# A change to a kernel

A Trainium2 kernel in raw Bass. Each change is traced through the code before it is run; then its result is given, and at the end why.

## The inputs

From the reference program:

~~~python
D_MODEL = 1024
BATCH = 1
SEQ = 1024
DEPTH = 1
DEC_BATCH = 8
DEC_SEQ = 4
PAST_LEN = 8192
PAGE_SIZE = 128
HEAD_DIM = 64
N_HEADS = 8
D_ATTN = N_HEADS * HEAD_DIM
D_CONV = D_MODEL - D_ATTN
CONV_WIDTH = 3
WINDOWS = (128, 512, 2048)
DILATIONS = (1, 4, 16)
MAX_WINDOW = max(WINDOWS)
Q_BLOCK = 128
D_IN = 3 * D_ATTN + 3 * D_CONV
D_FF = -(-8 * D_MODEL // (3 * 256)) * 256
RMS_EPS = 1e-6
ATTN_SCALE = HEAD_DIM ** -0.5
NEG_INF = -1e30
kernel_name = "hymba_longnet_shortconv_step"
_drawn_inputs = setup_inputs
def setup_inputs(seed: int = 0) -> dict:
    key = jax.random.key(seed)
    ks = jax.random.split(key, 16)
    f32 = jnp.float32
    n_buf = min(MAX_WINDOW, PAST_LEN)
    def nrm(k, shape, scale):
        return jax.random.normal(k, shape, f32) * scale
    return {
        'x_prompt': nrm(ks[0], (BATCH, SEQ, D_MODEL), 1.0),
        'x_sample': nrm(ks[1], (DEC_BATCH, DEC_SEQ, D_MODEL), 1.0),
        'state_attn_k': nrm(ks[2], (DEPTH, DEC_BATCH, n_buf, N_HEADS, HEAD_DIM), 1.0),
        'state_attn_v': nrm(ks[3], (DEPTH, DEC_BATCH, n_buf, N_HEADS, HEAD_DIM), 1.0),
        'state_conv': nrm(ks[4], (DEPTH, DEC_BATCH, CONV_WIDTH - 1, D_CONV), 1.0),
        'norm_mix_g': 1.0 + nrm(ks[5], (DEPTH, D_MODEL), 0.01),
        'w_in': nrm(ks[6], (DEPTH, D_MODEL, D_IN), D_MODEL ** -0.5),
        'w_conv': nrm(ks[7], (DEPTH, CONV_WIDTH, D_CONV), CONV_WIDTH ** -0.5),
        'w_out': nrm(ks[8], (DEPTH, D_ATTN + D_CONV, D_MODEL), (D_ATTN + D_CONV) ** -0.5),
        'norm_ffn_g': 1.0 + nrm(ks[9], (DEPTH, D_MODEL), 0.01),
        'w_gate': nrm(ks[10], (DEPTH, D_MODEL, D_FF), D_MODEL ** -0.5),
        'w_up': nrm(ks[11], (DEPTH, D_MODEL, D_FF), D_MODEL ** -0.5),
        'w_down': nrm(ks[12], (DEPTH, D_FF, D_MODEL), D_FF ** -0.5),
        'norm_final_g': 1.0 + nrm(ks[13], (D_MODEL,), 0.01),
    }
def setup_inputs(seed=0):
    import zlib
    import numpy as np
    out = dict(_drawn_inputs(seed))
    spreads = {}
    factors = {'norm_mix_g': 3.827,
     'norm_ffn_g': 39.864,
     'norm_final_g': 30.028,
     'state_attn_k': 2.942,
     'state_attn_v': 3.572}
    for name, (base, spread) in spreads.items():
        noise = np.random.default_rng([zlib.crc32(name.encode()), seed]).standard_normal(out[name].shape)
        drawn = base * np.exp(spread * noise) if base else spread * noise
        out[name] = __import__('jax').numpy.asarray(drawn.astype(out[name].dtype))
    for name, factor in factors.items():
        out[name] = (out[name] * factor).astype(out[name].dtype)
    return out
~~~

## The kernel

This version passes the check below. Parts that the changes do not touch are left out, as marked.

~~~python
from contextlib import ExitStack
import numpy as np
import concourse.bass as bass
from concourse import mybir
F32 = mybir.dt.float32
F32R = mybir.dt.float32r
I32 = mybir.dt.int32
I16 = mybir.dt.int16
ALU = mybir.AluOpType
ACT = mybir.ActivationFunctionType
AX = mybir.AxisListType
P = 128
D = 1024
KT = D // P
# ... lines 15 to 17 left out
TOK = PROMPT + SAMP
NC = 3
CH = TOK // NC
# ... lines 21 to 48 left out
def build(nc, xT, w, gains, taps, conv_state, state_k, state_v, yT, kT, v_out, conv_tail):
    with ExitStack() as ctx:
        def sb(name, shape, dt=F32):
            return ctx.enter_context(nc.sbuf_tensor(name, shape, dt))
        def sem(name):
            return ctx.enter_context(nc.semaphore(name))
# ... lines 55 to 69 left out
        out32 = sb("out32", [P, 4, CH])
# ... lines 71 to 75 left out
        g_sb = sb("g_sb", [P, 3, KT])
# ... lines 77 to 97 left out
        res = resid[:, :].rearrange("p (k t) -> p k t", k=KT)
# ... lines 99 to 102 left out
        sq6 = [sq[i // NC][:, CH * (i % NC):CH * (i % NC) + CH] for i in range(6)]
# ... lines 104 to 113 left out
        bias_h = [[work[:, 0:1024], work[:, TOK:TOK + 1024]],
                  [out32[:, :, :].rearrange("p a t -> p (a t)")[:, 0:1024], work[:, 2 * TOK:2 * TOK + 1024]]]
# ... lines 116 to 120 left out
        s_row = out32[:, :, :].rearrange("p a t -> p (a t)")[:, 0:ROW]
        o_b = resid[:, 0:512]
        stack = [resid[:, 5376:8448], late[:, 1, 4:8, :].rearrange("p k t -> p (k t)")[:, 0:3072]]
        st_q = [s[:, 0:1024] for s in stack]
        st_k = [s[:, 1024:2048] for s in stack]
        st_v = [s[:, 2048:3072].rearrange("p (k e) -> p k e", k=KT) for s in stack]
        late_p = late[:, 0, 4:8, :].rearrange("p k t -> p (k t)")
        p_turn = [[v_buf[:, b, :].rearrange("p (k t) -> p k t", k=KT) for b in range(2)],
                  [late_p[:, 2048 * b:2048 * b + 2048].rearrange("p (k t) -> p k t", k=KT) for b in range(2)]]
        recip = [[q_blk[:, t, 4 * h:4 * h + 4, :].rearrange("p b x -> p (b x)") for h in range(2)] for t in range(4)]
        o_mixed = [s_turn[:, 4 + 2 * b:6 + 2 * b, :].rearrange("p a t -> p (a t)") for b in range(2)]
        def prow(t, h):
            i = t % KT
            n = P * (i + 1)
            if i == 0:
                return out32[:, :, :].rearrange("p a t -> p (a t)")[:, 1024 + P * h:1024 + P * h + P]
            if i == 1:
                return s_turn[:, 2 * h:2 * h + 2, :].rearrange("p a t -> p (a t)")
            base, room = ((3840, 768), (0, 896), (1792, 1024))[(i - 2) % 3]
            return resid[:, base + room * h:base + room * h + n]
        ps = ctx.enter_context(nc.psum_tensor("ps", [P, 8, 512], F32))
        q_d = nc.dram_tensor("q_d", [4, P, TOK], F32).ap()
        consts_in, part_in = sem("consts_in"), sem("part_in")
        x_in = [sem(f"x_in{k}") for k in range(KT)]
        w_in = [sem(f"w_in{i}") for i in range(STAGE)]
        rows_stored = [sem(f"rows_stored{i}") for i in range(OUT_RING)]
        k_ld, v_ld = [sem("k_ld0"), sem("k_ld1")], [sem("v_ld0"), sem("v_ld1")]
        qk_in, v_in = [sem("qk_in0"), sem("qk_in1")], [sem("v_in0"), sem("v_in1")]
        x2_in = [sem(f"x2_in{k}") for k in range(KT)]
        y_out = sem("y_out")
        made = sem("made")
        w_split, part_split = sem("w_split"), sem("part_split")
        pool_chain = sem("pool_chain")
# ... lines 154 to 159 stand in the diff
        s_scored, s_turned, s_pv, s_chan = sem("s_scored"), sem("s_turned"), sem("s_pv"), sem("s_chan")
        scored, turned, pv_done = sem("scored"), sem("turned"), sem("pv_done")
        sq_done, root, hi_done = sem("sq_done"), sem("root"), sem("hi_done")
        row_copied, val_copied, h_copied, conv_hi = sem("row_copied"), sem("val_copied"), sem("h_copied"), sem("conv_hi")
        s_exped, s_copied = sem("s_exped"), sem("s_copied")
        exped, act_copied, mix_hi, v_kept = sem("exped"), sem("act_copied"), sem("mix_hi"), sem("v_kept")
        h_sq, silu_done, hid_hi = sem("h_sq"), sem("silu_done"), sem("hid_hi")
        dve_chain = sem("dve_chain")
        mean_sq, y_done, lo_done = sem("mean_sq"), sem("y_done"), sem("lo_done")
        kept, own_put = sem("kept"), sem("own_put")
        c_used, b_used, tail_done = sem("c_used"), sem("b_used"), sem("tail_done")
        s_biased, s_weighed, s_kept, s_mixed = sem("s_biased"), sem("s_weighed"), sem("s_kept"), sem("s_mixed")
        biased, rec_done = sem("biased"), sem("rec_done")
        dve_copied, mixed, mix_lo = sem("dve_copied"), sem("mixed"), sem("mix_lo")
        h_done, h_ss = sem("h_done"), sem("h_ss")
        last_cols, last_mean, last_root, last_rec, last_diag, last_spread = (
            sem(n) for n in ("last_cols", "last_mean", "last_root", "last_rec", "last_diag", "last_spread"))
        hidden, hid_lo, added = sem("hidden"), sem("hid_lo"), sem("added")
        block = ctx.enter_context(nc.Block())
        def norm_slot(i):
            return out32[:, 2 + i % 2, :]
        def cols(c):
            return slice(CH * c, CH * (c + 1))
        def fill_tiles(f):
            t, h, k0, nk = FILLS[f]
            if h == 2:
                return o_mixed[(t // 2 - 1) % 2], ps[:, 4 + f % 3, 0:256]
            return (p_turn[h][t // 2 % 2][:, k0:k0 + nk, P * (t % 2):P * (t % 2) + P],
                    ps[:, 4 + f % 3, 0:P * nk].rearrange("p (k t) -> p k t", k=nk))
        @block.sync
        def _(sp):
            def unit(u, slot=None):
                if slot is not None or u >= STAGE:
                    sp.wait_ge(w_split, 2 * (u - STAGE) + 2)
                s = u % STAGE if slot is None else slot
                sp.dma_start(w_stage[:, s, :], w[u]).then_inc(w_in[s], 16)
            sp.dma_start(g_sb[:, :, :], gains).then_inc(x_in[0], 16)
            sp.dma_start(res[:, 0, :], xT[:, 0, :]).then_inc(x_in[0], 16)
            sp.dma_start(w_stage[:, 0, 0:256], w[0][:, 0:256]).then_inc(part_in, 16)
            sp.dma_start(res[:, 1, :], xT[:, 1, :]).then_inc(x_in[1], 16)
            sp.dma_start(w_stage[:, 0, 256:1024], w[0][:, 256:1024]).then_inc(w_in[0], 16)
            for k in range(2, KT):
                sp.dma_start(res[:, k, :], xT[:, k, :]).then_inc(x_in[k], 16)
            sp.dma_start(taps_sb[:, :, :], taps).then_inc(consts_in, 16)
            sp.dma_start(cst_sb[:, :, :, :], conv_state).then_inc(consts_in, 16)
            for u in range(1, 4):
                unit(u)
            def load_keys(m):
                b, hp = divmod(m, 4)
                if m >= 2:
                    sp.wait_ge(s_scored, m - 1)
                sp.dma_start(k_ring[m % 2][:, :, SAMP * (1 - b):SAMP * (1 - b) + KEYS],
                             state_k[hp, :, 4 * b:4 * b + 4, :]).then_inc(k_ld[m % 2], 16)
            def load_values(n):
                b, i = divmod(n, KBLK)
                if n >= 2:
                    sp.wait_ge(s_pv, n - 1)
                sp.dma_start(v_ring[n % 2], state_v[i, :, 4 * b:4 * b + 4, :]).then_inc(v_ld[n % 2], 16)
            for u in range(QK_UNITS):
                for j in range(NC * u, NC * u + NC):
                    n, c = QK_ORDER[j]
                    sp.wait_ge(row_copied, j + 1)
                    sp.dma_start((q_d[n] if n < 4 else kT[n - 4])[:, cols(c)],
                                 out32[:, j % OUT_RING, :]).then_inc(rows_stored[j % OUT_RING], 16)
                for n in {5: (9, 10), 6: (11, 12), 7: (13,)}.get(u, (u + 4,)):
                    unit(n)
                if u in FIRST_KEYS_BEHIND:
                    sp.wait_ge(raw_lo, KT)
                    sp.wait_ge(sq_done, KT)
                    load_keys(FIRST_KEYS_BEHIND.index(u))
            for i in range(V_JOBS):
                j, (tt, vb) = QK_JOBS + i, divmod(i, 2)
                m = P if tt < VT - 1 else SAMP
                sp.wait_ge(val_copied, i + 1)
                sp.dma_start(v_out[tt * P:tt * P + m, 256 * vb:256 * vb + 256],
                             out32[0:m, j % OUT_RING, 0:256]).then_inc(rows_stored[j % OUT_RING], 16)
# ... lines 236 to 240 left out
            sp.wait_ge(job_done, QK_JOBS + V_JOBS)
# ... lines 242 to 264 left out
                    load_values(13)
            unit(25)
            def load_queries_keys(g):
                sp.dma_start(st_q[g % 2], q_d[g, :, 0:PROMPT]).then_inc(qk_in[g % 2], 16)
                sp.dma_start(st_k[g % 2], kT[g, :, 0:PROMPT]).then_inc(qk_in[g % 2], 16)
            def load_pair_values(g):
                sp.dma_start(st_v[g % 2], v_out[0:PROMPT, P * g:P * g + P].rearrange("(k p) n -> p k n", p=P)
                             ).then_inc(v_in[g % 2], 16)
            for s in range(OUT_RING):
                sp.wait_ge(rows_stored[s], 16 * ROWS_STORED[s])
            sp.wait_ge(s_scored, 8)
            sp.wait_ge(s_biased, 2)
            load_queries_keys(0)
            load_pair_values(0)
            unit(26)
            sp.wait_ge(job_done, IN_JOBS)
            load_queries_keys(1)
            load_pair_values(1)
            for g in (2, 3):
                unit(25 + g)
                sp.wait_ge(scored, KT * (g - 1))
                load_queries_keys(g)
                sp.wait_ge(pv_done, 4 * (g - 1))
                load_pair_values(g)
            sp.wait_ge(turned, fills_through(STEPS))
            for k in range(KT):
                sp.dma_start(res[:, k, :], xT[:, k, :]).then_inc(x2_in[k], 16)
            for u in range(OUT0 + 3 + STAGE, 37):
                unit(u)
            with sp.Fori(0, 10) as it:
                for s in range(6):
                    unit(6 * it + 37 + s, (37 + s) % STAGE)
# ... lines 297 to 303 stand in the diff
            sp.wait_ge(y_out, 16 * (NC * KT + 1))
        @block.gpsimd
        def _(pool):
            chain = Chain(pool, pool_chain)
            chain(pool.memset(ident[:, :], 0.0))
            pool.memset(ones[:, :], 1.0).then_inc(made, 1)
            chain(pool.affine_select(out=ident[:, :], in_=ident[:, :], compare_op=ALU.not_equal, fill=1.0,
                                     base=0, pattern=[[-1, P]], channel_multiplier=1))
            def split(u, slot, stage, arrived, released, hi=None, lo=None):
                pool.wait_ge(w_in[stage], arrived)
                if released is not None:
                    pool.wait_ge(job_done, released)
                    pool.tensor_tensor(gate_cell[:, 0:1], ones[:, 0:1], ones[:, 0:1], ALU.mult)
                hi, lo = (w_hi[:, slot, :], w_lo[:, slot, :]) if hi is None else (hi, lo)
                pool.tensor_copy(hi, w_stage[:, stage, :]).then_inc(w_split, 1)
                pool.wait_ge(w_split, 2 * u + 1)
                pool.tensor_tensor(lo, w_stage[:, stage, :], f32(hi), ALU.subtract).then_inc(w_split, 1)
            def straight(u):
                if QK_UNITS < u < CONV0:
                    split(u, None, u % STAGE, 16 * (u // STAGE + 1), None, v_hi[u - QK_UNITS], v_lo[u - QK_UNITS])
                    return
                if u in (FFN0 + 3, UNITS - 1):
                    split(u, None, u % STAGE, 16 * (u // STAGE + 1), None, last_hi, last_lo)
                    return
                before = FFN0 if u == FFN0 + 6 else u - 2 * RING if CONV0 <= u < CONV0 + 2 else u - RING
                if u == CONV0 + 2:
                    before = QK_UNITS
                split(u, u % RING, u % STAGE, 16 * (u // STAGE + 1), jobs_through(before) if u >= RING else None)
            pool.wait_ge(part_in, 16)
            pool.tensor_copy(w_hi[:, 0, 0:256], w_stage[:, 0, 0:256]).then_inc(part_split, 1)
            pool.wait_ge(part_split, 1)
            pool.tensor_tensor(w_lo[:, 0, 0:256], w_stage[:, 0, 0:256], f32(w_hi[:, 0, 0:256]), ALU.subtract
# ... lines 336 to 358 left out
            def spread_reciprocals(t):
# ... lines 360 to 364 left out
                for h in range(2):
                    x = 2 * (t % 4) + h
                    pool.tensor_scalar(recip[t % 4][h], ident[:, :], row_rec[:, x:x + 1], None, ALU.mult).then_inc(spread, 1)
# ... lines 368 to 381 left out
                    straight(OUT0 + 1)
                if t == 2 * KT:
                    straight(OUT0 + 2)
            for u in range(STEPS // 2 - 3, STEPS // 2):
                mixed_low(u)
            def hidden_low(it, u):
                g, half = lows_behind(u)
                if g is None:
                    return
                for i in range(NC * half, NC * half + NC):
                    f, c = divmod(i, NC)
                    pool.wait_ge(hid_hi, 12 * it + 6 * g + i + 1)
                    pool.tensor_tensor(pair_lo[:, 2 * (g % 2) + f, cols(c)], silu[:, f, cols(c)],
                                       f32(pair_hi[:, 2 * (g % 2) + f, cols(c)]), ALU.subtract).then_inc(hid_lo, 1)
            pool.wait_ge(pv_done, STEPS // 2)
            for u in range(OUT0 + 3, FFN0 + 16):
                if u == FFN0 + 1:
                    pool.wait_ge(lo_done, KT)
                straight(u)
                hidden_low(0, u)
            with pool.Fori(0, 4) as it:
                for s in range(12):
                    u = FFN0 + 16 + s
                    split(12 * it + u, u % RING, u % STAGE, 96 * it + 16 * (u // STAGE + 1),
                          72 * it + jobs_through(u - RING))
                    hidden_low(it, u)
            straight(UNITS - 2)
            hidden_low(0, UNITS - 2)
            straight(UNITS - 1)
            for j, (n, c) in enumerate(LAST_ORDER[:-2]):
                pool.wait_ge(h_sq, NC * KT + j + 1)
                if n == 0:
                    pool.tensor_copy(ssum[:, cols(c)], sq6[j % 6]).then_inc(last_ss, 1)
# ... lines 415 to 420 stand in the diff
                pe.wait_ge(w_split, 2 * u + 2)
            def three_pass(out, unit_slot, k, wcols, rhs_hi, rhs_lo, first, last):
                w = (last_hi, last_lo) if unit_slot is None else (w_hi[:, unit_slot], w_lo[:, unit_slot])
                hi, lo = w[0][:, wcols], w[1][:, wcols]
                pe.matmul(out, hi, rhs_hi, start=first, stop=False)
                pe.matmul(out, hi, rhs_lo, start=False, stop=False)
                return pe.matmul(out, lo, rhs_hi, start=False, stop=last)
            def tile_job(bank, c, slot, lows=None):
                for k in range(KT):
                    if lows is not None:
                        pe.wait_ge(lo_done, lows + k + 1)
                    mm = three_pass(ps[:, bank, 0:CH], slot, k, slice(P * k, P * k + P),
                                    act_hi[:, k, cols(c)], act_lo[:, k, cols(c)], k == 0, k == KT - 1)
                mm.then_inc(job_done, 1)
            pe.wait_ge(made, 1)
            pe.wait_ge(part_split, 2)
            for k in range(KT):
                if k == 2:
                    unit_ready(0)
                pe.wait_ge(raw_lo, k + 1)
                for c in range(NC):
                    mm = three_pass(ps[:, IN_BANK + c, 0:CH], 0, k, slice(P * k, P * k + P),
                                    act_hi[:, k, cols(c)], act_lo[:, k, cols(c)], k == 0, k == KT - 1)
                    if k == KT - 1:
                        mm.then_inc(job_done, 1)
            def first_sum(c):
                if c < 2:
                    pe.wait_ge(sq_added, KT - 1)
                else:
                    pe.wait_ge(mean_sq, 1)
                pe.matmul(ps[:, c % 2, 0:CH], ones[:, :], ssum[:, cols(c)], start=True, stop=True).then_inc(ss_done, 1)
            def column_sums():
                pe.wait_ge(mean_sq, 2)
# ... lines 454 to 587 left out
            def out_job(j):
# ... lines 589 to 597 left out
                for i, k in enumerate((4, 5, 6, 7, 0, 1, 2, 3)):
# ... lines 599 to 601 left out
                    mm = three_pass(ps[:, j % OUT_BANKS, 0:CH], (OUT0 + n) % RING, k, slice(P * k, P * k + P),
                                    hi[:, k % 4, cols(c)], lo[:, k % 4, cols(c)], i == 0, i == KT - 1)
# ... lines 604 to 612 left out
            def last_conv_part(x):
                for k in (2 * x, 2 * x + 1):
                    mm = three_pass(ps[:, conv_bank(CONV_JOBS - 1), 0:CH], (CONV_UNITS - 1) % RING, k,
                                    slice(P * k, P * k + P), act_hi[:, k, cols(NC - 1)], act_lo[:, k, cols(NC - 1)],
# ... lines 617 to 679 left out
            def last_columns(c):
                pe.wait_ge(last_ss, KT * c + KT)
                for x, o in enumerate(LAST_TILES):
                    mm = pe.matmul(ps[:, c, x:x + 1], ssum[:, CH * c + o:CH * c + o + P], ones[:, 0:1],
                                   start=True, stop=True)
                mm.then_inc(last_cols, 1)
            def keep_busy(times):
                pe.wait_ge(y_done, NC * KT + KT)
                for _ in range(times):
                    pe.matmul(ps[:, 0, 0:P], ones[:, :], ones[:, :], start=True, stop=True)
            def final_columns():
# ... lines 691 to 693 left out
                for x, o in enumerate(LAST_TILES):
                    pe.matmul(ps[:, 2 + x, 0:1], ssum[:, CH * c + o:CH * c + o + P], ones[:, 0:1], start=True, stop=False)
# ... lines 696 to 704 left out
            def last_rows(c, bank):
                pe.wait_ge(last_diag, 3 * c + 3)
                for x, o in enumerate(LAST_TILES):
                    mm = pe.matmul(ps[:, bank, o:o + P], ones[:, :], s_turn[:, (3 * c + x) % 8, :], start=True, stop=True)
                mm.then_inc(last_spread, 1)
            def sum_of_squares(c):
# ... lines 711 to 714 left out
                pe.matmul(ps[:, bank, 0:CH], ones[:, :], ssum[:, cols(c)], start=True, stop=True).then_inc(ss_all, 1)
# ... lines 716 to 735 left out
                        elif it == 0 and g == 1:
                            pe.wait_ge(hidden, FIRST_GATES.index((n, c)) + 1)
                        else:
                            pe.wait_ge(hidden, 12 * it + 6 * (g - 1) + 3 * n + c + 1)
                        tile_job(3 * (n % 2) + c, c, u % RING)
            def down(it, g, last=False):
                u0 = UNITS - 2 if last else FFN0 + 6 * (g + 1) + 2
                unit_ready(u0 + 1 if last else 12 * it + u0 + 1)
                pe.wait_ge(hid_lo, 12 * it + 6 * g + 6)
                if not last:
                    pe.wait_ge(hidden, 12 * it + 6 * (g + 1) + 1)
                for i in range(NC * KT):
                    n, c = LAST_ORDER[i] if last else divmod(i, NC)
                    if last and i >= LAST_RING:
                        pe.wait_ge(h_done, NC * KT + i - LAST_RING + 1)
                    elif last and last_bank(i) == 6:
                        pe.wait_ge(added, NC * KT * (GROUPS - 1))
                    elif not last and i >= 2:
                        pe.wait_ge(added, 48 * it + 24 * g + i - 1)
                    for f in range(2):
                        hi, lo = (last_hi, last_lo) if last and f else (w_hi[:, (u0 + f) % RING], w_lo[:, (u0 + f) % RING])
                        hi, lo = hi[:, P * n:P * n + P], lo[:, P * n:P * n + P]
                        out = ps[:, last_bank(i) if last else 6 + i % 2, 0:CH]
                        x_hi, x_lo = (t[:, 2 * (g % 2) + f, cols(c)] for t in (pair_hi, pair_lo))
                        pe.matmul(out, hi, x_hi, start=(f == 0), stop=False)
                        pe.matmul(out, hi, x_lo, start=False, stop=False)
                        mm = pe.matmul(out, lo, x_hi, start=False, stop=(f == 1))
                    mm.then_inc(job_done, 1)
                    if last and i in LAST_COLUMNS_BEHIND:
                        last_columns(LAST_COLUMNS_BEHIND.index(i))
                    if last and i in LAST_ROWS_BEHIND:
                        c = LAST_ROWS_BEHIND.index(i)
                        last_rows(c, c)
# ... lines 769 to 774 stand in the diff
                    gate_up(it, g)
                    down(it, g - 1)
            down(5, 0, last=True)
        @block.scalar
        def _(act):
            def copy(out, in_):
                return act.activation(out, in_, ACT.Copy)
            def take_root(which, c):
                act.wait_ge(mean_sq, NC * which + c + 1)
                r = rstd if which else r_in
                act.activation(r[:, cols(c)], r[:, cols(c)], ACT.Sqrt).then_inc(root, 1)
            def normal_hi(c, ks=range(KT)):
                for k in ks:
                    i = KT * c + k
                    act.wait_ge(y_done, i + 1)
                    copy(act_hi[:, k, cols(c)], norm_slot(i)).then_inc(hi_done, 1)
            def raw_high(k):
                act.wait_ge(x_in[k], 16 if k else 32)
                act.activation(act_hi[:, k, :], res[:, k, :], ACT.Copy, scale=g_sb[:, 0, k:k + 1]).then_inc(raw_hi, 1)
            def raw_square(k):
                if k >= 3:
                    act.wait_ge(sq_added, k - 2)
                act.activation(sq[k % 2] if k else ssum, res[:, k, :], ACT.Square).then_inc(sq_done, 1)
            for k in range(KT):
                raw_high(k)
            raw_square(0)
            act.wait_ge(w_in[1], 16)
            act.wait_ge(w_split, 2)
            copy(w_hi[:, 1, :], w_stage[:, 1, :]).then_inc(w_split, 1)
            for k in range(1, KT):
                raw_square(k)
            for c in range(NC):
                take_root(0, c)
# ... lines 808 to 810 left out
            for j in range(QK_JOBS, QK_JOBS + V_JOBS):
# ... lines 812 to 820 left out
                if tt == VT - 1:
                    act.activation(v_s[:, 256 * vb:256 * vb + 256], src, ACT.Copy, scale=r).then_inc(v_kept, 1)
                act.activation(out32[0:m, j % OUT_RING, 0:256], src, ACT.Copy, scale=r).then_inc(val_copied, 1)
            def sample_exp(b):
                act.wait_ge(s_biased, b + 1)
                act.activation(s_row, s_row, ACT.Exp, scale=-1.0, bias=s_neg[:, b:b + 1],
# ... lines 827 to 844 left out
            def exponential(t, h):
                x = 2 * (t % 4) + h
                act.wait_ge(biased, 2 * t + h + 1)
                act.activation(prow(t, h), prow(t, h), ACT.Exp, scale=-1.0, bias=row_neg[:, x:x + 1],
# ... lines 849 to 879 left out
            def square(which, j):
# ... lines 881 to 889 left out
                act.activation(sq6[j % 6] if which else ps[:, OUT_BANKS, 0:CH], res[:, n, cols(c)], ACT.Square
                               ).then_inc(h_sq, 1)
            def first_silu():
                for i, (f, c) in enumerate(FIRST_GATES):
                    act.wait_ge(job_done, OUT_JOB0 + 24 + FIRST_JOBS.index((f, c)) + 1)
                    yield act.activation(silu[:, f, cols(c)], ps[:, 3 * f + c, 0:CH], ACT.Silu).then_inc(silu_done, 1)
# ... lines 896 to 918 left out
            def gates(it, g, first=False):
                job = 72 * it + FFN_JOB0 + 36 * g
                if first:
                    for _ in first_silus:
                        pass
                for i in range(0 if first else 6):
                    f, c = divmod(i, NC)
                    act.wait_ge(job_done, job + i + 1)
                    act.wait_ge(hid_lo, 12 * it + 6 * (g - 1) + i + 1)
                    act.activation(silu[:, f, cols(c)], ps[:, 3 * f + c, 0:CH], ACT.Silu).then_inc(silu_done, 1)
                for i in range(6):
                    f, c = divmod(i, NC)
                    act.wait_ge(hidden, FIRST_GATES.index((f, c)) + 1 if first else 12 * it + 6 * g + i + 1)
                    if not first:
                        act.wait_ge(job_done, job)
                    copy(pair_hi[:, 2 * (g % 2) + f, cols(c)], silu[:, f, cols(c)]).then_inc(hid_hi, 1)
            def last_roots(c):
                act.wait_ge(last_mean, c + 1)
                act.activation(r_last[:, 3 * c:3 * c + 3], r_last[:, 3 * c:3 * c + 3], ACT.Sqrt).then_inc(last_root, 1)
            def last_diagonals(c):
                act.wait_ge(last_rec, c + 1)
                for x in range(3 if c < NC - 1 else 2):
                    act.activation(s_turn[:, (3 * c + x) % 8, :], ident[:, :], ACT.Copy,
                                   scale=r_last[:, 3 * c + x:3 * c + x + 1]).then_inc(last_diag, 1)
            gates(0, 0, first=True)
            with act.Fori(0, 5) as it:
                for g in (1, 2):
                    gates(it, g)
            act.activation(r_last[:, 3 * NC - 1:3 * NC], ones[:, 0:1], ACT.Sqrt)
            for j in range(NC * KT):
                square(1, j)
                if j in LAST_COLUMNS_BEHIND:
                    last_roots(LAST_COLUMNS_BEHIND.index(j))
                if j - 1 in LAST_COLUMNS_BEHIND:
# ... lines 953 to 958 stand in the diff
            def count_steps(out, age, age_n, n_i, a, b, scale):
                yield chain(dve.tensor_scalar(n_i, age_n, 3, None, ALU.bitwise_and))
                yield chain(dve.tensor_scalar(b, n_i, 0.0, None, ALU.is_equal))
                yield chain(dve.scalar_tensor_tensor(a, age, 512.0, b, ALU.is_le, ALU.mult))
                yield chain(dve.scalar_tensor_tensor(a, age, 128.0, a, ALU.is_le, ALU.add))
                yield chain(dve.tensor_scalar(n_i, age_n, 15, None, ALU.bitwise_and))
                yield chain(dve.tensor_scalar(b, n_i, 0.0, None, ALU.is_equal))
                yield chain(dve.scalar_tensor_tensor(b, age, 2048.0, b, ALU.is_le, ALU.mult))
                yield chain(dve.tensor_tensor(a, a, b, ALU.add))
                yield chain(dve.scalar_tensor_tensor(a, age, 0.0, a, ALU.is_ge, ALU.mult))
                yield chain(dve.tensor_scalar(b, a, 0.0, MASKED * scale, ALU.is_equal, ALU.mult))
                yield chain(dve.tensor_scalar(out, a, 2.0, LN2 * scale, ALU.is_equal, ALU.mult))
                yield chain(dve.tensor_tensor(out, out, b, ALU.add))
                yield chain(dve.tensor_scalar(b, a, 3.0, LN3 * scale, ALU.is_equal, ALU.mult))
                yield chain(dve.tensor_tensor(out, out, b, ALU.add))
            def row_constants():
                chain(dve.tensor_scalar(row_i[:, 1:2], row_i[:, 0:1], 3, None, ALU.arith_shift_right))
                chain(dve.tensor_scalar(row_i[:, 2:3], row_i[:, 1:2], 3, None, ALU.bitwise_and))
                chain(dve.tensor_scalar(row_i[:, 3:4], row_i[:, 0:1], 7, None, ALU.bitwise_and))
                chain(dve.tensor_copy(row_f[:, 1:4], row_i[:, 1:4]))
                chain(dve.tensor_scalar(slope_i[:, :], row_f[:, 3:4], -2.0 ** 23, 129 * 2.0 ** 23, ALU.mult, ALU.add))
                chain(dve.tensor_scalar(slope_n[:, :], slope_i[:, :].bitcast(F32), -1.0, None, ALU.mult))
                chain(dve.tensor_scalar(head_mask[:, :, :], head_i, row_f[:, 3:4], None, ALU.is_equal))
                chain(dve.tensor_scalar(sel_t[:, :], col_i[:, :], row_f[:, 1:2], None, ALU.is_equal))
            def key_steps():
                token, turn = row_f[:, 1:2], row_f[:, 2:3]
                own = key_age.rearrange("p (n k) -> p n k", k=SAMP)[:, 0:30:29, :]
                ok = key_a.rearrange("p (n k) -> p n k", k=SAMP)[:, 0:30:29, :]
                yield chain(dve.tensor_scalar(key_age[:, SAMP:SAMP + KEYS], key_i[:, :], turn, None, ALU.add))
                yield chain(dve.tensor_scalar(own, own_i[:, :, :], token, None, ALU.add))
                yield chain(dve.tensor_scalar(ok, own, turn, None, ALU.is_le))
                yield chain(dve.scalar_tensor_tensor(own, own, 1.0, ok, ALU.add, ALU.mult))
# ... lines 991 to 993 left out
                yield chain(dve.scalar_tensor_tensor(key_bias, key_age, slope_n[:, 0:1], key_bias, ALU.mult, ALU.add))
# ... lines 995 to 998 left out
            def mean_square(which, c):
# ... lines 1000 to 1004 left out
                dve.tensor_scalar((rstd if which else r_in)[:, cols(c)], ps[:, bank, 0:CH], 1.0 / D, EPS, ALU.mult, ALU.add).then_inc(mean_sq, 1)
            def inverse_root(c):
                dve.wait_ge(root, NC + c + 1)
                chain(dve.reciprocal(rstd[:, cols(c)], rstd[:, cols(c)]))
            def normals(c, ks):
                def low(i):
                    k = i % KT
                    dve.wait_ge(hi_done, i + 1)
                    dve.tensor_tensor(act_lo[:, k, cols(c)], norm_slot(i), f32(act_hi[:, k, cols(c)]),
                                      ALU.subtract).then_inc(lo_done, 1)
                for k in ks:
# ... lines 1016 to 1018 left out
                    dve.scalar_tensor_tensor(norm_slot(i), res[:, k, cols(c)], g_sb[:, 1, k:k + 1], rstd[:, cols(c)],
                                             ALU.mult, ALU.mult).then_inc(y_done, 1)
# ... lines 1021 to 1024 left out
            def raw_low(k):
                dve.wait_ge(raw_hi, k + 1)
                dve.scalar_tensor_tensor(act_lo[:, k, :], res[:, k, :], g_sb[:, 0, k:k + 1], f32(act_hi[:, k, :]),
                                         ALU.mult, ALU.subtract).then_inc(raw_lo, 1)
# ... lines 1029 to 1033 left out
            def first_rstd(c):
                dve.wait_ge(root, c + 1)
                chain(dve.reciprocal(r_in[:, cols(c)], r_in[:, cols(c)]))
            def column_rstd():
                dve.wait_ge(col_root, 1)
                dve.reciprocal(r_col[:, :], r_col[:, :]).then_inc(col_rec, 1)
                chain(dve.tensor_tensor(r_in2, r_in, r_in, ALU.mult))
# ... lines 1041 to 1056 left out
            def row_out(j):
# ... lines 1058 to 1060 left out
                dve.tensor_tensor(out32[:, j % OUT_RING, :], ps[:, IN_BANK + j % 6, 0:CH], r_in[:, cols(QK_ORDER[j][1])],
                                  ALU.mult).then_inc(row_copied, 1)
# ... lines 1063 to 1065 left out
            dve.tensor_scalar(r_col[:, 0:VT - 1], ps[:, 1, 0:VT - 1], 1.0 / D, EPS, ALU.mult, ALU.add)
            dve.tensor_scalar(r_col[0:SAMP, VT - 1:VT], ps[0:SAMP, 1, VT - 1:VT], 1.0 / D, EPS, ALU.mult, ALU.add
# ... lines 1068 to 1077 left out
            for j in range(QK_JOBS + V_JOBS):
# ... lines 1079 to 1084 left out
                src = out32[:, j % OUT_RING, :]
                if j < QK_JOBS and QK_ORDER[j][1] == NC - 1:
# ... lines 1087 to 1089 left out
                    if n < 4:
                        for hh in range(2):
                            r = slice(HD * hh, HD * hh + HD)
                            dve.tensor_copy(q_blk[r, n, :, :].rearrange("p b (t h) -> p b t h", t=NT)[:, :, :, 2 * n + hh],
                                            src[r, CH - SAMP:CH].rearrange("p (b t) -> p b t", b=NB)).then_inc(kept, 1)
                    else:
                        dve.tensor_copy(k_s[:, n - 4, :], src[:, CH - SAMP:CH]).then_inc(kept, 1)
# ... lines 1097 to 1118 left out
            def sample_weighed(b):
# ... lines 1120 to 1122 left out
                dve.scalar_tensor_tensor(o_b, ps[:, 2, :], s_rec[:, b:b + 1],
                                         head_mask[:, :, :].rearrange("p h d -> p (h d)"), ALU.mult,
                                         ALU.mult).then_inc(s_weighed, 1)
# ... lines 1126 to 1129 left out
            def conv_gated(p):
                for c in range(NC):
                    cj = 9 * p + c
                    dve.wait_ge(job_done, QK_JOBS + V_JOBS + cj + 1)
                    dve.tensor_tensor(h_c[:, cols(c)], ps[:, conv_bank(cj), 0:CH], r_in2[:, cols(c)],
                                      ALU.mult).then_inc(h_copied, 1)
                for c in range(NC):
# ... lines 1137 to 1139 left out
                    gate = ps[:, conv_bank(cj), 0:CH]
                    if c < NC - 1:
                        dve.tensor_tensor(u_c[:, 2 + CH * c:2 + CH * c + CH], gate, h_c[:, cols(c)],
                                          ALU.mult).then_inc(c_used, 1)
                    else:
                        n = CH - SAMP
                        chain(dve.tensor_tensor(u_c[:, 2 + CH * c:2 + PROMPT], gate[:, 0:n], h_c[:, CH * c:PROMPT], ALU.mult))
                        dve.tensor_tensor(u_s[:, :, 2:6], gate[:, n:CH].rearrange("p (b t) -> p b t", b=NB),
                                          h_c[:, PROMPT:].rearrange("p (b t) -> p b t", b=NB),
                                          ALU.mult).then_inc(c_used, 1)
                chain(dve.tensor_copy(u_s[:, :, 0:2], cst_sb[:, p, :, :]))
                dve.wait_ge(c_used, NC * p + NC)
            def conv_taps(p):
# ... lines 1153 to 1155 left out
                for k in range(3):
                    w_k = taps_sb[:, p, k:k + 1]
                    for acc, u in ((acc_c[:, 0:PROMPT], u_c[:, k:k + PROMPT]), (acc_s, u_s[:, :, k:k + NT])):
                        if k == 0:
                            chain(dve.tensor_scalar(acc, u, w_k, None, ALU.mult))
                        else:
                            chain(dve.scalar_tensor_tensor(acc, u, w_k, acc, ALU.mult, ALU.add))
                chain(dve.tensor_tensor(acc_c, acc_c, r_in, ALU.mult))
# ... lines 1164 to 1166 left out
            def conv_out(p, c):
                cj = 9 * p + 2 * NC + c
                dve.wait_ge(job_done, QK_JOBS + V_JOBS + cj + 1)
                dve.tensor_tensor(acc_c[:, cols(c)], ps[:, conv_bank(cj), 0:CH], acc_c[:, cols(c)],
                                  ALU.mult).then_inc(b_used, 1)
            def head_bias(g, h):
                chain(dve.scalar_tensor_tensor(bias_h[h][g % 2], age_i[:, :], -8.0 * SLOPE[2 * g + h], count8,
                                               ALU.mult, ALU.add))
# ... lines 1175 to 1193 left out
            def mixed_out(u):
                dve.wait_ge(pv_done, u + 1)
                dve.wait_ge(act_copied, copies(rec_fill(u))[1])
                dve.tensor_tensor(o_mixed[u % 2], ps[:, 7, 0:256], o_mixed[u % 2], ALU.mult).then_inc(mixed, 1)
# ... lines 1198 to 1262 left out
            def add_product(which, j):
# ... lines 1264 to 1268 left out
                dve.tensor_tensor(res[:, n, cols(c)], ps[:, bank, 0:CH], res[:, n, cols(c)],
                                  ALU.add).then_inc(h_done, 1)
            def add_squares(j):
                n, c = OUT_ORDER[j]
                dve.wait_ge(h_sq, j + 1)
                if n == 0:
                    dve.tensor_copy(ssum[:, cols(c)], ps[:, OUT_BANKS, 0:CH]).then_inc(h_ss, 1)
                else:
                    dve.wait_ge(h_ss, OUT_ORDER.index((n - 1, c)) + 1)
                    dve.tensor_tensor(ssum[:, cols(c)], ps[:, OUT_BANKS, 0:CH], ssum[:, cols(c)], ALU.add).then_inc(h_ss, 1)
# ... lines 1279 to 1305 left out
            def hidden_of(it, g, first=False):
                for i in range(6):
# ... lines 1308 to 1311 left out
                    dve.tensor_tensor(silu[:, f, cols(c)], ps[:, 3 * f + c, 0:CH], silu[:, f, cols(c)],
                                      ALU.mult).then_inc(hidden, 1)
            hidden_of(0, 0, first=True)
            with dve.Fori(0, 5) as it:
                for g in (1, 2):
                    hidden_of(it, g)
                    for i in range(NC * KT):
                        n, c = divmod(i, NC)
                        dve.wait_ge(job_done, 72 * it + FFN_JOB0 + 36 * g + 12 + i + 1)
                        dve.tensor_tensor(res[:, n, cols(c)], ps[:, 6 + i % 2, 0:CH], res[:, n, cols(c)],
                                          ALU.add).then_inc(added, 1)
            def last_means(c):
                dve.wait_ge(last_cols, c + 1)
                sums = ps[:, c, 0:3] if c < NC - 1 else ps[:, 2:5, 0]
                dve.tensor_scalar(r_last[:, 3 * c:3 * c + 3], sums, 1.0 / D, EPS, ALU.mult, ALU.add
                                  ).then_inc(last_mean, 1)
            def last_reciprocals(c):
                dve.wait_ge(last_root, c + 1)
                dve.reciprocal(r_last[:, 3 * c:3 * c + 3], r_last[:, 3 * c:3 * c + 3]).then_inc(last_rec, 1)
                if c == NC - 1:
                    dve.wait_ge(last_rec, c + 1)
                    dve.tensor_scalar(s_turn[:, (3 * c + 2) % 8, :], ident[:, :], r_last[:, 3 * c + 2:3 * c + 3], None,
                                      ALU.mult).then_inc(last_diag, 1)
            def last_normals(c, ks):
                dve.wait_ge(last_spread, c + 1)
                for k in ks:
                    dve.scalar_tensor_tensor(res[:, k, cols(c)], res[:, k, cols(c)], g_sb[:, 2, k:k + 1],
                                             ps[:, c, 0:CH], ALU.mult, ALU.mult).then_inc(y_done, 1)
            for j in range(NC * KT):
                add_product(1, j)
                for c in range(2):
                    if j == LAST_COLUMNS_BEHIND[c]:
                        last_means(c)
                    if j == LAST_COLUMNS_BEHIND[c] + 1:
                        last_reciprocals(c)
                if LAST_ROWS_BEHIND[0] <= j < LAST_ROWS_BEHIND[0] + KT:
                    last_normals(0, [j - LAST_ROWS_BEHIND[0]])
                if j == LAST_ROWS_BEHIND[1] + 1:
                    last_normals(1, [0])
            last_normals(1, range(1, 4))
            last_means(2)
# ... lines 1353 to 1359 stand in the diff
    def __call__(self, ins):
        ins.then_inc(self.sem, 1)
        self.n += 1
        self.eng.wait_ge(self.sem, self.base + self.n)
    def loop(self, it, per, turns):
        self.base, self.per, self.turns = it * per, per, turns
        return self.n
    def end(self, start):
        assert self.n - start == self.per, (self.n - start, self.per)
        self.base, self.n = 0, start + self.per * self.turns
QK_ORDER = [(n, c) for n in range(QK_UNITS) for c in range(NC)]
OUT_ORDER = [(n, c) for c in range(NC) for n in (0, 1)] + [(n, c) for n in range(2, OUT_UNITS - 3) for c in range(NC)] + [
    (n, c) for c in range(NC) for n in range(OUT_UNITS - 3, OUT_UNITS)]
LAST_ORDER = [(n, c) for c in range(NC) for n in range(KT)]
FIRST_GATES = [(f, c) for c in range(NC) for f in range(2)]
FIRST_JOBS = [(n, c) for c in range(NC) for n in range(4)]
H_ORDERS = [OUT_ORDER, LAST_ORDER]
CONV_RING = 5
OUT_RING = 4
IN_BANK = 2
STEPS = 4 * KT
FIRST_KEYS_BEHIND = [1, 2]
SCORES_BEHIND = [0, 1, 4, 7]
LATE_SCORES_BEHIND = [4, 4, 9, 12]
VALUES_BEHIND = [3, 5, 7, 9, 10, 11, 13]
LATE_VALUES_BEHIND = [19, 20, 21, 22, 23, 25, 26]
OUT_JOB0 = IN_JOBS
FFN_JOB0 = OUT_JOB0 + 24 + 12 - 36
LAST_JOB0 = OUT_JOB0 + 24 + 12 + 36 * (GROUPS - 1)
BIAS_BEHIND = [6, 7, 11, 12, 19, 20]
OUT_BANKS = 5
SUMS_BEHIND = [18, 22]
LAST_COLUMNS_BEHIND = [10, 18]
# ... lines 1393 to 1398 stand in the diff
    return max(j for j, (n, cc) in enumerate(OUT_ORDER) if cc == c) + 1
def jobs_through(u):
    if u < QK_UNITS:
        return QK_ORDER.index((u, NC - 1)) + 1
    if u < CONV0:
        return QK_JOBS + V_JOBS
    if u < OUT0:
        return QK_JOBS + V_JOBS + NC * (u - CONV0 + 1)
    if u < FFN0:
        return IN_JOBS + OUT_ORDER.index((u - OUT0, NC - 1)) + 1
    if u < FFN0 + 4:
        return IN_JOBS + len(OUT_ORDER) + FIRST_JOBS.index((u - FFN0, NC - 1)) + 1
    g, s = divmod(u - FFN0 - 4, 6)
    base = OUT_JOB0 + 24 + 12 + 36 * g
    return base + (NC * (s + 1) if s < 4 else 36)
def lows_behind(u):
    if u in (FFN0 + 5, FFN0 + 6):
        return 0, u - FFN0 - 5
    g, s = divmod(u - FFN0 - 3, 6)
    return (g, s) if g >= 1 and s < 2 else (None, None)
def conv_bank(cj):
    return {CONV_JOBS - 2: 3, CONV_JOBS - 1: 7}.get(cj, 3 + cj % CONV_RING)
def conv_before(cj):
    return max(b for b in range(-CONV_RING, cj) if conv_bank(b) == conv_bank(cj))
def kept_through(j):
    return sum((2 if n < 4 else 1) for n, c in QK_ORDER[:j + 1] if c == NC - 1)
ROWS_STORED = [len(range(s, QK_JOBS + V_JOBS, OUT_RING)) for s in range(OUT_RING)]
def fills():
    out = []
    for t in range(STEPS):
        i = t % KT
        out += [(t, h, 0, min(i + 1, 4)) for h in range(2)]
# ... lines 1431 to 1509 left out
~~~

## The check

Each version is built for the chip and then run in the instruction-level simulator with its race detector on. The run must end, and the outputs must be finite and agree with the reference within bounds. A version can fail by a data race, a semaphore race, a deadlock, NaN or inf, wrong values, a read of memory that it has not written, or a refusal by the build. The simulator fills memory that was never written with NaN and refuses most reads of bytes that still belong to an earlier tile. The race detector takes semaphore waits and drains, with what follows from them, as order. Queue order serves between TensorE's matmuls and transposes, except in the row-tile case below; on another engine it does not order a compute instruction's write after an earlier compute instruction's read, whatever the distance. It also counts as data races, when nothing orders them, two engines on one PSUM bank and 32-partition quadrant, reads included; two matmuls from different row tiles of one tiling mode into one bank and quadrant; and two Pool instructions in which different Q7 cores both read or both write the same 16 partitions, the cores being counted from each operand's start partition. A wait on an engine's compute instruction covers its earlier compute instructions. Most reads of SBUF or PSUM bytes last written under another tensor's name are refused, padding included.

## Change 1, to the kernel above

~~~diff
--- before.py
+++ after.py
@@ -154,6 +154,7 @@
         raw_hi, raw_lo, sq_added = sem("raw_hi"), sem("raw_lo"), sem("sq_added")
         cols_summed, col_mean, col_root, col_rec = (sem(n) for n in ("cols_summed", "col_mean", "col_root", "col_rec"))
         spread, last_ss = sem("spread"), sem("last_ss")
+        gain_spread, pool_y = sem("gain_spread"), sem("pool_y")
         conv_lo, q_zeroed = sem("conv_lo"), sem("q_zeroed")
         ss_done, ss_all = sem("ss_done"), sem("ss_all")
         job_done = sem("job_done")
@@ -297,7 +298,10 @@
             unit(97)
             for i in range(NC * KT):
                 c, k = divmod(i, KT)
-                sp.wait_ge(y_done, NC * KT + i + 1)
+                if i < NC * KT - POOL_LAST:
+                    sp.wait_ge(y_done, NC * KT + i + 1)
+                else:
+                    sp.wait_ge(pool_y, i - (NC * KT - POOL_LAST) + 1)
                 sp.dma_start(yT[:, k, cols(c)], res[:, k, cols(c)]).then_inc(y_out, 16)
             sp.wait_ge(tail_done, 4)
             sp.dma_start(conv_tail, tail_sb[:, :, :]).then_inc(y_out, 16)
@@ -415,6 +419,11 @@
                 else:
                     pool.wait_ge(last_ss, j)
                     pool.tensor_tensor(ssum[:, cols(c)], ssum[:, cols(c)], sq6[j % 6], ALU.add).then_inc(last_ss, 1)
+            for x in range(POOL_LAST):
+                k = KT - POOL_LAST + x
+                pool.wait_ge(gain_spread, x + 1)
+                pool.tensor_tensor(res[:, k, cols(NC - 1)], res[:, k, cols(NC - 1)], out32[:, x, :], ALU.mult
+                                   ).then_inc(pool_y, 1)
         @block.tensor
         def _(pe):
             def unit_ready(u):
@@ -769,6 +778,7 @@
                 if last:
                     final_columns()
                     last_rows(2, 2)
+                    last_rows(2, 5)
             gate_up(0, 0, first=True)
             for it in range(5):
                 for g in (1, 2):
@@ -953,6 +963,11 @@
                     last_diagonals(LAST_COLUMNS_BEHIND.index(j - 1))
             last_roots(2)
             last_diagonals(2)
+            act.wait_ge(last_spread, NC + 1)
+            for x in range(POOL_LAST):
+                k = KT - POOL_LAST + x
+                act.activation(out32[:, x, :], ps[:, 5, 0:CH], ACT.Copy, scale=g_sb[:, 2, k:k + 1]
+                               ).then_inc(gain_spread, 1)
         @block.vector
         def _(dve):
             chain = Chain(dve, dve_chain)
@@ -1353,7 +1368,7 @@
             last_normals(1, range(4, 5))
             last_reciprocals(2)
             last_normals(1, range(5, 8))
-            last_normals(2, range(KT))
+            last_normals(2, range(KT - POOL_LAST))
 class Chain:
     def __init__(self, eng, sem):
         self.eng, self.sem, self.base, self.n = eng, sem, 0, 0
@@ -1393,6 +1408,7 @@
 LAST_ROWS_BEHIND = [13, 21]
 LAST_TILES = [0, P, CH - P]
 LAST_RING = 5
+POOL_LAST = 2
 def last_bank(i):
     return 3 + i % LAST_RING
 def chunk_end(c):
~~~

### Trace

1. The diff, hunk by hunk.
 - Semaphores: adds `gain_spread` and `pool_y`.
 - Sync: output rows with `i >= NC * KT - POOL_LAST` wait on `pool_y` instead of `y_done`.
 - Pool: appends two in-place multiplies of `res[:, k, cols(NC - 1)]` by `out32[:, x, :]`, incrementing `pool_y`.
 - Tensor: appends `last_rows(2, 5)`, which writes PSUM bank 5 and increments `last_spread`.
 - Scalar: appends a wait on `last_spread` and two copies from bank 5 into `out32` slots 0 and 1, scaled by `g_sb[:, 2, k:k + 1]`, incrementing `gain_spread`.
 - Vector: the last `last_normals(2, ...)` stops at `KT - POOL_LAST`.
 - Constants: `POOL_LAST = 2`.

2. Numbers. `KT` is 8 and `NC` is 3. The prompt is 1024 tokens and the sample 8 * 4 = 32, so `TOK` = 1056 and `CH` = 352. `cols(2)` is 704:1056. `LAST_TILES` is [0, 128, 224]. The new loops run x = 0, 1 with k = 6, 7.

3. Sync counts. `y_done` gets 24 from the FFN normals, then 8, 8 and now 6 from the last ones, 46 in all. For i = 0 the wait is 25; for i = 12 it is 37; for i = 21 it is 46, the last increment. For i = 22, `divmod(22, 8)` is (2, 6) with `pool_y` >= 1, and for i = 23 it is (2, 7) with `pool_y` >= 2. Pool's x = 0 writes k = 6 and x = 1 writes k = 7, so rows and counts agree. Does any other wait expect the lost two? The printed `keep_busy` waits for 32, which is still reached. `y_out` still gets 24 rows plus the tail, matching 16 * 25.

4. Bank 5, written by `last_rows(2, 5)`. Who held it before? `last_bank(i)` = 3 + i % 5 is 5 for i = 2, 7, 12, 17, 22. The Vector engine reads job 22 in `add_product(1, 22)`. Could the new matmuls meet that read? They sit behind `pe.wait_ge(last_diag, 3 * c + 3)`, which is 9. The Scalar engine gives 3 + 3 + 2 and the Vector engine gives one, in `last_reciprocals(2)`, so 9 needs the Vector increment, which follows its loop over all 24 `add_product` calls. A wait on that instruction covers job 22's read. The printed line of `final_columns` uses banks 2 + x, that is 2, 3 and 4. The collision with an earlier reader does not exist.

5. Bank contents. The three matmuls write columns 0:128, 128:256 and 224:352. Columns 224:256 are written twice, each time with start=True, so the later one overwrites with the same token's value; the Trainium skill's PSUM page says `first_mm` clears bits, not data, so columns 0:224 stay. All 352 columns read by the Scalar engine are written. Operands: `s_turn` slots 6, 7 and (8 % 8) = 0 hold the diagonals that `last_rows(2, 2)` has just read, and nothing printed overwrites them in between.

6. `last_spread` counts: c = 0 gives 1, c = 1 gives 2, bank 2 gives 3, bank 5 gives 4. `act.wait_ge(last_spread, NC + 1)` is 4. The Vector engine's last wait is 3 and so does not need the new call. Only the Tensor engine increments it, and the page on that engine says matmuls complete in program order, so neither wait can be met by a different increment. Bank 2 is read by the Vector engine while the Tensor engine writes bank 5 or the Scalar engine reads it: different banks. Nothing printed follows `last_rows(2, 5)` on the Tensor engine.

7. `out32` slots 0 and 1, floats 0:704 per partition. Is another user still live? The FFN normals use `norm_slot`, slots 2 and 3. Attention's `bias_h[1][0]`, the `s_row` row and the row ring were used phases earlier; the exponentials in `prow(t, h)` with i = 0 lie at 1024:1280. Rows stored by DMA were waited for by Sync on `rows_stored` before later weight loads, which reach the Tensor engine through Pool's `w_split`, then the Scalar engine through `job_done`. The definition of `sq` is left out. Were one half laid over `out32`, the Pool sums over `LAST_ORDER[:-2]` would be the readers at issue, and the omitted wait in `final_columns` would decide; no printed line shows such an overlay. Each element is written by the Scalar engine before `pool.wait_ge(gain_spread, x + 1)` passes.

8. Scalar operands. `g_sb` arrives under `x_in[0]`, whose 32 this engine awaits in `raw_high(0)`; row 2 is in the same DMA. A [P, 1] scale with Copy from PSUM to SBUF is legal. The result is inverse rms times gain k, in every column.

9. Pool's in-place product. Could it meet `add_product` writing the same row? Rows (6, 2) and (7, 2) are j = 22 and 23. The chain is Vector, `last_diag` 9, Tensor, `last_spread` 4, Scalar, `gain_spread`, Pool. The Scalar engine's `square(1, 22)` and `square(1, 23)` read these rows before its own increments, so those reads are covered too. The Vector engine now stops at k = 5, so its concurrent writes are to other bytes. Both Pool inputs and the output are SBUF and start at partition 0, so each Q7 core stays on its own partitions; PSUM is never touched by Pool. The two products use different rows and different slots.

10. Cycle check. Pool waits on Scalar, Scalar on Tensor, Tensor on `last_diag`, which needs neither Pool's new work nor `y_done` beyond the old values. Sync waits last. The chain ends. Values: residual times gain times inverse root, in another multiplication order, which moves only the rounding.

11. Weighing. The riskiest new access is the bank 5 write after job 22's read, closed by `pe.wait_ge(last_diag, 3 * c + 3)` at 9, followed by Pool's in-place write, closed by `pool.wait_ge(gain_spread, x + 1)`. No fault follows from the printed lines; what remains is the omitted part of `final_columns` and the aliases. The forecast is a pass.

Verdict before the run: it passes the check (chance of passing: 90 in 100).

### Result

The version passed the check.

## Why change 1 passed

A near version failed with a data race:

~~~text
PsumBankConflict: PSUM bank conflict (core 0): Activation READ(ps) and the earlier DVE READ(ps) both use PSUM bank 2, partitions 0-31, and nothing orders them: the earlier instruction is DVE instruction #884 and engine Activation is only synchronized with DVE instructions through #875.
[cut]
~~~

From that version to this one:

~~~diff
--- before.py
+++ after.py
@@ -779,4 +779,5 @@
                     final_columns()
                     last_rows(2, 2)
+                    last_rows(2, 5)
             gate_up(0, 0, first=True)
             for it in range(5):
@@ -963,8 +964,8 @@
             last_roots(2)
             last_diagonals(2)
-            act.wait_ge(last_spread, NC)
+            act.wait_ge(last_spread, NC + 1)
             for x in range(POOL_LAST):
                 k = KT - POOL_LAST + x
-                act.activation(out32[:, x, :], ps[:, NC - 1, 0:CH], ACT.Copy, scale=g_sb[:, 2, k:k + 1]
+                act.activation(out32[:, x, :], ps[:, 5, 0:CH], ACT.Copy, scale=g_sb[:, 2, k:k + 1]
                                ).then_inc(gain_spread, 1)
         @block.vector
~~~

The easiest break was the Scalar engine reading the broadcast inverse root from the bank the Vector engine is reading. `last_normals(2, range(KT - POOL_LAST))` reads `ps[:, c, 0:CH]`, bank 2, six times, while the Scalar engine makes its two scaled copies. Nothing orders those two streams: both start from `last_spread`.

The near version waited for `NC` and read `ps[:, NC - 1, 0:CH]`, also bank 2. Its message names an Activation read and a DVE read of `ps` in bank 2, partitions 0-31, with Activation synchronized only through an earlier DVE instruction. The rule is in the message and in the Trainium skill's PSUM page: two engines on one bank and quadrant collide, two reads included.

Here `last_rows(2, 5)` makes a second copy in bank 5, and the Scalar engine waits for `NC + 1` and reads `ps[:, 5, 0:CH]`. Bank 5's earlier Vector reads, the last at job 22, are behind `pe.wait_ge(last_diag, 3 * c + 3)`: a count of nine needs the Vector engine's one increment in `last_reciprocals(2)`, after its `add_product` loop. Pool's in-place product waits on `gain_spread`, at the end of the same chain.

On a chip. No chip run of this version is shown, and a pass in the simulator leaves that open.

The trace in hindsight. The forecast was right. Step 6 decided it with "different banks" for the Vector and Scalar reads, and step 4 cleared bank 5 through the Vector engine's share of the nine `last_diag` increments. Recounted: 8 Scalar diagonals plus one Vector give 9; `last_spread` reaches 4; `y_done` reaches 46; `y_out` reaches 16 * 25. Step 7 rested on left-out lines for the layout of `sq`, and step 4 on the printed part of `final_columns`; the pass settles for the simulator that neither hides a conflict. Step 11 named the bank 5 write as the riskiest access; the near run shows the two-reader case of step 6 was at least as close.

To carry over. When a second engine is given a share of work that reads a PSUM result, check whether both engines read the same bank and quadrant with no wait between them, since two reads collide as well.
